# A change to a kernel

A Trainium2 kernel in raw Bass. Each change is traced through the code before it is run; then its result is given, and at the end why.

## The inputs

From the reference program:

~~~python
D_MODEL = 2048
BATCH = 1
SEQ = 256
DEPTH = 2
DEC_BATCH = 8
DEC_SEQ = 8
PAST_LEN = 2048
PAGE_SIZE = 128
N_MIXERS = 2
N_DELTA_LAYERS = (DEPTH + 1) // N_MIXERS
N_POOL_LAYERS = DEPTH // N_MIXERS
EXPAND = 2
D_INNER = EXPAND * D_MODEL
HEAD_DIM = 128
N_QK_HEADS = D_MODEL // HEAD_DIM
N_V_HEADS = D_INNER // HEAD_DIM
QK_DIM = N_QK_HEADS * HEAD_DIM
CONV_WIDTH = 4
CONV_DIM = 2 * QK_DIM + D_INNER
DELTA_IN_DIM = CONV_DIM + D_INNER + 2 * N_V_HEADS
CHUNK = 64
POOL_WINDOWS = (2, 4, 8, 16)
N_POOL_GROUPS = len(POOL_WINDOWS)
POOL_GROUP_DIM = D_INNER // N_POOL_GROUPS
POOL_BUF = max(POOL_WINDOWS) - 1
NORM_EPS = 1e-6
kernel_name = 'hybrid_gated_delta_pool_decoder_step'
_drawn_inputs = setup_inputs
def setup_inputs(seed: int = 0) -> dict:
    key = jax.random.key(seed)
    ks = jax.random.split(key, 20)
    f32 = jnp.float32
    nd, npl = N_DELTA_LAYERS, N_POOL_LAYERS
    dt = jnp.exp(jax.random.uniform(ks[7], (nd, N_V_HEADS), f32, np.log(1e-3), np.log(1e-1)))
    return {
        'x_prompt': jax.random.normal(ks[0], (BATCH, SEQ, D_MODEL), f32),
        'x_sample': jax.random.normal(ks[1], (DEC_BATCH, DEC_SEQ, D_MODEL), f32),
        'state_delta': 0.1 * jax.random.normal(ks[2], (nd, DEC_BATCH, N_V_HEADS, HEAD_DIM, HEAD_DIM), f32),
        'cache_conv': jax.random.normal(ks[3], (nd, DEC_BATCH, CONV_WIDTH - 1, CONV_DIM), f32),
        'cache_pool': jax.random.normal(ks[4], (npl, DEC_BATCH, POOL_BUF, D_INNER), f32),
        'norm_w': 1.0 + 0.02 * jax.random.normal(ks[5], (DEPTH, D_MODEL), f32),
        'final_norm_w': 1.0 + 0.02 * jax.random.normal(ks[6], (D_MODEL,), f32),
        'delta_w_in': jax.random.normal(ks[8], (nd, D_MODEL, DELTA_IN_DIM), f32) * D_MODEL ** -0.5,
        'delta_conv_w': jax.random.normal(ks[9], (nd, CONV_WIDTH, CONV_DIM), f32) * CONV_WIDTH ** -0.5,
        'delta_a_log': jnp.log(jax.random.uniform(ks[10], (nd, N_V_HEADS), f32, 1.0, 16.0)),
        'delta_dt_bias': dt + jnp.log(-jnp.expm1(-dt)),
        'delta_o_norm_w': 1.0 + 0.02 * jax.random.normal(ks[11], (nd, HEAD_DIM), f32),
        'delta_w_out': jax.random.normal(ks[12], (nd, D_INNER, D_MODEL), f32) * D_INNER ** -0.5,
        'pool_w_in': jax.random.normal(ks[13], (npl, D_MODEL, 2 * D_INNER), f32) * D_MODEL ** -0.5,
        'pool_w_group': jax.random.normal(ks[14], (npl, N_POOL_GROUPS, POOL_GROUP_DIM, POOL_GROUP_DIM), f32) * POOL_GROUP_DIM ** -0.5,
        'pool_scale': 1.0 + 0.02 * jax.random.normal(ks[15], (npl, D_INNER), f32),
        'pool_w_out': jax.random.normal(ks[16], (npl, D_INNER, D_MODEL), f32) * D_INNER ** -0.5,
    }
def setup_inputs(seed=0):
    import zlib
    import numpy as np
    out = dict(_drawn_inputs(seed))
    spreads = {}
    factors = {'final_norm_w': 2.789, 'delta_o_norm_w': 4.822, 'pool_scale': 6.801}
    for name, (base, spread) in spreads.items():
        noise = np.random.default_rng([zlib.crc32(name.encode()), seed]).standard_normal(out[name].shape)
        drawn = base * np.exp(spread * noise) if base else spread * noise
        out[name] = __import__('jax').numpy.asarray(drawn.astype(out[name].dtype))
    for name, factor in factors.items():
        out[name] = (out[name] * factor).astype(out[name].dtype)
    return out
~~~

## The kernel

This version passes the check below. Parts that the changes do not touch are left out, as marked.

~~~python
import concourse.bass as bass
from concourse import mybir
P = 128
NPT, NSEQ, SLEN = 256, 8, 8
T = NPT + NSEQ * SLEN
DM, DI = 2048, 4096
KT = DM // P
NH = DM // P
QKV = 2 * DM + DI
TAPS = 4
SW = SLEN + TAPS - 1
S_AT = NPT + TAPS - 1
# ... lines 13 to 15 left out
NG = len(WINDOWS)
# ... lines 17 to 20 left out
EPS = 1e-6
NEG = -1e30
TILE_LEVELS = 5
BL = 32
# ... lines 25 to 32 left out
POOL = OUT_A + 64
OUT_B = POOL + 40 * NG
EARLY = 6
J_POOL = 16
# ... lines 37 to 39 left out
EGL = 30
def build(nc, x_prompt, x_sample, state_delta, cache_conv, cache_pool, norm_w, final_norm_w, delta_w_in,
          delta_conv_w, delta_a_log, delta_dt_bias, delta_o_norm_w, delta_w_out, pool_w_in, pool_w_group,
          pool_scale, pool_w_out, y_prompt, y_sample, new_sd_p, new_cc_p, new_cp_p, new_sd_s, new_cc_s, new_cp_s):
    def place(at, name, shape, dt=F32):
        size = 1 if dt == U8 else 4
        for n in shape:
            size *= n
        t = nc.alloc_sbuf_tensor_at(name, [P] + list(shape), dt, offset=at[0])
        at[0] += (size + 31) // 32 * 32
        return t
# ... lines 51 to 58 left out
    ident = place(m, "ident", [P])
    ones = place(m, "ones", [P])
# ... lines 61 to 65 left out
    vecs = place(m, "vecs", [96])
    convw = place(m, "convw", [NH, 4, TAPS])
    table = place(m, "table", [NH, 50])
    small = place(m, "small", [64])
# ... lines 70 to 113 left out
    pc = place(a, "pc", [TILE_LEVELS - 1, 5, BL])
# ... lines 115 to 117 left out
    ht = place(g, "ht", [KT, T])
    xtok = place(g, "xtok", [3, DM])
# ... lines 120 to 124 left out
    crow = place(g, "crow", [2, P])
    lv = place(g, "lv", [TILE_LEVELS, BL])
    tri_p = place(g, "tri_p", [P])
    tri_s = place(g, "tri_s", [P])
    blk_s = place(g, "blk_s", [P])
    shift = place(g, "shift", [P])
    gvec = place(g, "gvec", [2, 32])
    graw = place(e, "graw", [3, 64])
    gtail = place(e, "gtail", [64])
    gfeat = place(e, "gfeat", [T])
    gt = place(e, "gt", [3, 32])
    gy = place(e, "gy", [3, 32])
    ge = place(e, "ge", [3, 32])
    gg = place(e, "gg", [3, 32])
    gcs = place(e, "gcs", [3, 32])
    gsb = place(e, "gsb", [NSEQ, 32])
    gct = place(e, "gct", [80])
    gcr = place(e, "gcr", [P])
    c = [shared + KT * T * 4]
    bhi = place(c, "bhi", [KT, T], F32R)
    blo = place(c, "blo", [KT, T], F32R)
# ... lines 146 to 152 stand in the diff
    s2z = place(w, "s2z", [8, T])
    ubuf = place(w, "ubuf", [2, PW])
    ws_a = place(w, "ws_a", [2, PW])
    ws_b = place(w, "ws_b", [2, PW])
    pooled = place(w, "pooled", [2, T])
    ztanh = place(w, "ztanh", [2, T])
    cp_in = place(w, "cp_in", [256])
    cp_out = place(w, "cp_out", [256])
    ptail = place(w, "ptail", [2, 79])
    rcount = place(w, "rcount", [NG, PB + 1])
    rb2 = place(w, "rb2", [T])
    assert g[0] <= kept
    assert max(a[0], g[0], c[0], w[0]) <= nc.sbuf_usable_end
    assert c[0] <= w[0] - T * 4 and y[0] <= m[0]
    ps = nc.alloc_psum_tensor("ps", [P, 8, 512], F32)
    D0, D1, D2, D3 = (ps[:, n, :] for n in (4, 5, 6, 7))
    ht_dram = nc.dram_tensor("ht_save", (P, KT * T), F32, kind="Internal").ap()
    gc_dram = nc.dram_tensor("gc_rows", (NH * 5, P), F32, kind="Internal").ap()
    sems = {}
    def E(name):
        if name not in sems:
            sems[name] = nc.alloc_semaphore(name)
        return sems[name]
# ... lines 176 to 183 left out
    def blocks(v, n):
        return v.rearrange("p (u c) -> p u c", u=n)
# ... lines 186 to 196 left out
    def kq_blocks(m, half):
        at = (2 * m + half) * P
# ... lines 199 to 213 left out
    def one_block(slot, w3, k0, c1):
        dst = wraw[:, slot, :].rearrange("p (k c) -> p k c", k=PK)
        return ((dst[:, 0:2, :], w3[:, k0:k0 + 2, bass.ds(c1, 256)]),
                (dst[:, 2:4, :], w3[:, k0 + 2:k0 + 4, bass.ds(c1, 256)]))
# ... lines 218 to 226 left out
    def k_tile(slot, k_w, hi, lo, k_x, pair, first, last, halves=(0, 1)):
        mm = nc.tensor.matmul
        for h in halves:
            w = slice(256 * k_w + P * h, 256 * k_w + P * h + P)
            o = ps[:, 2 * pair + h, 0:T]
            mm(o, whi[:, slot, w], hi[:, k_x, :], start=first, stop=False)
            mm(o, whi[:, slot, w], lo[:, k_x, :], start=False, stop=False)
            done = mm(o, wlo[:, slot, w], hi[:, k_x, :], start=False, stop=last)
        return done
    X_BANKS = (4, 5, 6, 7, 1)
    BY_ACT = (0, 2, 4, 6) + tuple(range(8, KT))
    BY_DVE = (1, 3, 5, 7)
    def tile_bank(k):
        return ps[:, X_BANKS[k % 5], :]
    def tile_kept(eng, k):
        if k in BY_ACT:
            eng.wait_ge(E("act_tiles"), BY_ACT.index(k) + 1)
        else:
            eng.wait_ge(E("dve_tiles"), BY_DVE.index(k) + 1)
    sq_tok = convout[:].rearrange("p n c -> p (n c)")
    def delta_sp(sp):
        def two_blocks(slot, k0, c1, c2):
            dst = wraw[:, slot, :].rearrange("p (k c) -> p k c", k=PK)
            return ((dst[:, :, 0:P], w_in[:, k0:k0 + PK, bass.ds(c1, P)]),
# ... lines 251 to 267 left out
        def cache_rows(i):
            cc = cache_conv[0].rearrange("b r c -> (b r) c")
            for q, c0 in enumerate((i * P, i * P + DM, i * 256 + 2 * DM, i * 256 + (2 * DM + P))):
                sp.dma_start(cc_in[32 * q:32 * q + 24, :], cc[:, bass.ds(c0, P)]).then_inc(E("cc_landed"), 16)
        def head_piece(i, n, j):
            load(sp, n + j, j % 4, two_blocks(j, PK * j, i * P, i * P + DM) if j < 4 else
                 one_block(j % 4, w_in, PK * (j % 4), i * 256 + (2 * DM if j < 8 else QKV)))
# ... lines 275 to 292 left out
        def cache_store(i):
            sp.wait_ge(E("cc_out"), i + 1)
            s_rows, p_rows = new_cc_s[0].rearrange("b r c -> (b r) c"), new_cc_p[0, 0]
            for q, c0 in enumerate((i * P, i * P + DM, i * 256 + 2 * DM, i * 256 + (2 * DM + P))):
                sp.dma_start(s_rows[:, bass.ds(c0, P)], cc_out[32 * q:32 * q + 24, :]).then_inc(E("cc_dma"), 16)
                sp.dma_start(p_rows[:, bass.ds(c0, P)], cc_out[32 * q + 24:32 * q + 27, :]).then_inc(E("cc_dma"), 16)
# ... lines 299 to 339 left out
        early = ht[:, 0:EARLY, :].rearrange("p k t -> p (k t)")
# ... lines 341 to 356 left out
        sp.dma_start(ht[:, EARLY:KT, :].rearrange("p k t -> p (k t)"), ht_dram[:, EARLY * T:KT * T]
                     ).then_inc(E("ht_in"), 16)
        states_out(NH - 1)
    def delta_pool(pool):
        gp = nc.gpsimd
        for t in (ident, mask_p, tri_p, blk_s):
            gp.memset(t[:], 0.0 if t in (ident, mask_p) else 1.0).then_inc(E("consts"), 1)
        gp.memset(ones[:], 1.0).then_inc(E("consts"), 1)
# ... lines 365 to 372 left out
        keep_where(ident[:], ident[:], 0, [[-1, P]], 1, 1.0, ALU.not_equal).then_inc(E("ident"), 1)
# ... lines 374 to 380 left out
        pool.wait_ge(E("ident"), 1)
        for h in range(2):
            gp.tensor_copy(shift[:, 64 * h:64 * h + 64], ident[:, 64:P]).then_inc(E("consts"), 1)
# ... lines 384 to 389 left out
        for step in range(3):
            for k in range(TILE_LEVELS):
                b = 1 << k
                n = 16 // b
                for h in range(4):
                    r = slice(BL * h, BL * h + BL)
# ... lines 396 to 412 left out
        for h in range(4):
            r = slice(BL * h, BL * h + BL)
            unit = ident[r, BL * h:BL * h + BL].rearrange("p (o c) -> p o c", o=1)
            gp.tensor_copy(x0[r, :, :], unit.to_broadcast([BL, 5, BL])).then_inc(E("consts"), 1)
            pool.wait_ge(E("consts"), 66 + 2 * h)
            gp.tensor_copy(pc[r, :, :, :].rearrange("p k u c -> p (k u) c"), unit.to_broadcast([BL, 20, BL])).then_inc(E("consts"), 1)
# ... lines 419 to 424 left out
        def decay_hidden(i):
# ... lines 426 to 430 left out
            gp.tensor_tensor(dec_t[:, 4, :], dec[:, 4, :], hide_s[:], ALU.add).then_inc(E("hidden"), 1)
# ... lines 432 to 442 left out
        def delta(n, next_hidden):
# ... lines 444 to 451 left out
            gp.tensor_tensor(dmask[:], seqmask[:, 0:4], seqmask[:, 4:8], ALU.add).then_inc(E("d_mask"), 1)
# ... lines 453 to 465 left out
            gp.tensor_tensor(small[:, 40:41], ones[:, 0:1], ones[:, 0:1], ALU.mult).then_inc(E("pool_round"), 1)
# ... lines 467 to 469 left out
    def delta_act(act):
        sc = nc.scalar
        def tile(k):
            act.wait_ge(E("tiles_t"), k + 1)
            sc.activation(ht[:, k, :], tile_bank(k)[:, 0:T], ACT.Copy).then_inc(E("act_tiles"), 1)
        act.wait_ge(E("consts"), 8)
        sc.activation(small[:, 63:64], ones[:, 0:1], ACT.Sqrt)
        for m, rows in enumerate((P, P, 64)):
            act.wait_ge(E(f"x_in{m}"), 16)
            sc.activation(sq_x[0:rows, DM * m:DM * m + DM], xtok[0:rows, m, :], ACT.Square,
                          accum_out=small[0:rows, 3 + m:4 + m]).then_inc(E("sumsq"), 1)
        tile(0)
        act.wait_ge(E("ms"), 1)
        sc.activation(small[:, 6:8], small[:, 0:2], ACT.Sqrt)
        sc.activation(small[0:64, 8:9], small[0:64, 2:3], ACT.Sqrt).then_inc(E("rms"), 1)
# ... lines 485 to 489 left out
        for k in range(KT):
# ... lines 491 to 495 left out
            if k == 8:
                act.wait_ge(E("act_tiles"), 12)
                act.wait_ge(E("dve_tiles"), 4)
                act.dma_start(ht_dram, ht[:].rearrange("p k t -> p (k t)")).then_inc(E("ht_saved"), 16)
            act.wait_ge(E("xnorm"), k + 1)
# ... lines 501 to 508 left out
        sc.activation(gt[:], graw[:, :, 0:32], ACT.Tanh, scale=0.5).then_inc(E("g_act"), 1)
# ... lines 510 to 512 left out
        sc.activation(ge[:], ge[:], ACT.Exp, scale=-1.0).then_inc(E("g_act"), 1)
# ... lines 514 to 538 left out
        def z_evac(i, used):
# ... lines 540 to 544 left out
            sc.activation(zraw[:, 1, :], ps[:, 1, 0:T], ACT.Copy).then_inc(E("z_evac"), 1)
# ... lines 546 to 574 left out
        def silus(i):
# ... lines 576 to 578 left out
            sc.activation(silu[:, 0:2, :], convout[:, 0:2, :], ACT.Tanh, scale=0.5).then_inc(E("tanh"), 1)
            sc.activation(silu[:, 2:4, :], convout[:, 2:4, :], ACT.Tanh, scale=0.5).then_inc(E("tanh"), 1)
# ... lines 581 to 587 left out
        def branch_hi(ch):
            sc.activation(xhi[:, 4 * ch:4 * ch + 4, :], branch[:, 4 * ch:4 * ch + 4, :], ACT.Copy).then_inc(E("b_hi"), 1)
        def delta(n, split, cached, store, next_silus, quarter, v_next, tail_next):
# ... lines 591 to 612 left out
            sc.activation(gate[:], zraw[:], ACT.Tanh, scale=0.5).then_inc(E("z_tanh"), 1)
# ... lines 614 to 629 left out
            for k in range(1, TILE_LEVELS + 1):
                units = 5 if k < S_LEVELS else 4
                if k == TILE_LEVELS:
                    act.wait_ge(E("lp5"), n)
                    sc.activation(p5[:], blocks(D0[:, 0:P], 4), ACT.Copy).then_inc(E("p5"), 1)
                    split(8)
                act.wait_ge(E("lxt"), (n - 1) * 5 + k)
                if k == 1:
                    sc.activation(yc[:], blocks(D1[:, 0:160], 5), ACT.Copy).then_inc(E("y1"), 1)
# ... lines 639 to 648 left out
                if k in (2, 3):
                    for q in range(6) if k == 2 else range(6, 16):
                        last = sc.activation(s_s[:, q // 2, q % 2, :], s_s[:, q // 2, q % 2, :], ACT.Copy,
                                             scale=cur[:, EGL + 4 + q:EGL + 5 + q])
# ... lines 653 to 658 left out
            sc.activation(p6[0:64, :, :], blocks(D0[0:64, 0:256], 4), ACT.Copy).then_inc(E("p6"), 1)
# ... lines 660 to 663 left out
            sc.activation(ym[0:64, 0:4, 64:P], blocks(D1[0:64, 0:256], 4), ACT.Copy).then_inc(E("y6"), 1)
            act.wait_ge(E("u_ps"), n * 2 - 1)
            sc.activation(u_m[:], blocks(D1[:, 0:384], 3), ACT.Copy).then_inc(E("u_sb"), 1)
# ... lines 667 to 671 left out
            sc.activation(s_p[:], blocks(D0[:, 0:256], 2), ACT.Copy).then_inc(E("s0"), 1)
# ... lines 673 to 675 left out
            sc.activation(u_m[:, 0:2, :], blocks(D2[:, 0:256], 2), ACT.Copy).then_inc(E("u_sb"), 1)
# ... lines 677 to 683 left out
            sc.activation(small[:, 60:61], ones[:, 0:1], ACT.Copy).then_inc(E("act_round"), 1)
# ... lines 685 to 703 left out
        sc.activation(small[:, 61:62], ones[:, 0:1], ACT.Copy).then_inc(E("act_round"), 1)
# ... lines 705 to 716 left out
    def delta_dve(dve):
        v = nc.vector
        def tile(k):
            dve.wait_ge(E("tiles_t"), k + 1)
            v.tensor_copy(ht[:, k, :], tile_bank(k)[:, 0:T]).then_inc(E("dve_tiles"), 1)
# ... lines 722 to 724 left out
        v.tensor_scalar(small[0:64, 2:3], small[0:64, 5:6], 1.0 / DM, EPS, ALU.mult, ALU.add).then_inc(E("ms"), 1)
        dve.wait_ge(E("rms"), 1)
        v.reciprocal(small[:, 9:11], small[:, 6:8])
        v.reciprocal(small[0:64, 11:12], small[0:64, 8:9]).then_inc(E("rinv"), 1)
        dve.wait_ge(E("rinv"), 1)
        dve.wait_ge(E("ident"), 1)
        for m, rows in enumerate((P, P, 64)):
# ... lines 732 to 738 left out
        v.tensor_scalar(vecs[:, V_SCALE:V_O + 1], ps[:, 0, 320 + V_SCALE:321 + V_O], 0.5, None, ALU.mult).then_inc(E("vecs"), 1)
        v.tensor_copy(rb[:], ps[:, 0, 0:T]).then_inc(E("rb"), 1)
        dve.wait_ge(E("rb"), 1)
        dve.wait_ge(E("vecs"), 1)
        def conv_table():
# ... lines 744 to 749 left out
            last.then_inc(E("vecs"), 1)
# ... lines 751 to 754 left out
        for k in range(KT):
# ... lines 756 to 758 left out
            v.scalar_tensor_tensor(sq[:, k % 4, :], ht[:, k, :], vecs[:, k:k + 1], rb[:], ALU.mult, ALU.mult
                                   ).then_inc(E("xnorm"), 1)
# ... lines 761 to 768 left out
        v.tensor_copy(gfeat[:], ps[:, 3, 0:T]).then_inc(E("g_in"), 1)
# ... lines 770 to 781 left out
        v.tensor_tensor(gy[:], graw[:, :, 32:64], gvec[:, 1:2, :].to_broadcast([P, 3, 32]), ALU.add).then_inc(E("g_in"), 1)
# ... lines 783 to 792 left out
        v.scalar_tensor_tensor(gg[:], gy[:], 0.0, ge[:], ALU.max, ALU.add).then_inc(E("g_vec"), 1)
# ... lines 794 to 803 left out
        v.tensor_scalar(ge[:], gt[:], 0.25, 0.25, ALU.mult, ALU.add).then_inc(E("g_vec"), 1)
# ... lines 805 to 820 left out
        v.tensor_scalar(blocks(gct[:], NH), table[:, :, GC:GC + 5], -1.0, None, ALU.mult).then_inc(E("g_vec"), 1)
# ... lines 822 to 832 left out
        def conv(i, half, j):
            done = i * 16 + 8 * half
            if j == 0:
                dve.wait_ge(E("next"), i + 1)
                dve.wait_ge(E("cc_evac"), i + 1)
                dve.wait_ge(E("v_evac" if half else "qk_evac"), i + 1)
# ... lines 839 to 854 left out
        def branch_lo(ch):
            dve.wait_ge(E("b_hi"), ch + 1)
            v.tensor_tensor(xlo[:, 4 * ch:4 * ch + 4, :], branch[:, 4 * ch:4 * ch + 4, :],
                            xhi[:, 4 * ch:4 * ch + 4, :].bitcast(F32), ALU.subtract).then_inc(E("b_lo"), 1)
# ... lines 859 to 864 left out
        def delta(n, d, split, conv_next, weights_next, decays_next, silus_next, quarter):
# ... lines 866 to 876 left out
            v.tensor_scalar(small[:, 3:6], small[:, 57:60], 4 * EPS, None, ALU.add).then_inc(E("sums"), 1)
            v.tensor_copy(k_tok[:], blocks(D1[:, 0:384], 3)).then_inc(E("k_tok"), 1)
# ... lines 879 to 881 left out
            v.reciprocal(small[:, 21:24], small[:, 3:6]).then_inc(E("r2"), 1)
# ... lines 883 to 895 left out
            v.tensor_scalar(small[:, 0:3], small[:, 54:57], float(P), 4 * P * EPS, ALU.mult, ALU.add).then_inc(E("sums"), 1)
# ... lines 897 to 923 left out
            v.scalar_tensor_tensor(gate[:], gate[:], 1.0, zraw[:], ALU.add, ALU.mult).then_inc(E("gate"), 1)
            split(3)
            for k in range(1, TILE_LEVELS + 1):
                units = 5 if k < S_LEVELS else 4
                if k < TILE_LEVELS:
                    dve.wait_ge(E("c_all"), 1)
                    dve.wait_ge(E(f"lp{k}"), n)
                    v.copy_predicated(half_blocks(pc[:, k - 1, 0:units, :], k, 1),
                                      level[:, k:k + 1, 0:16].rearrange("p o (j b) -> p o j b", b=1 << k).to_broadcast(
                                          [P, units, 16 >> k, 1 << k]), packed(D0, units, k)).then_inc(E(f"p{k}"), 1)
# ... lines 934 to 954 left out
                else:
                    dve.wait_ge(E("lx"), n)
                    v.tensor_copy(xm[BL:64, :, 0:BL], blocks(D2[BL:64, 0:P], 4)).then_inc(E("x5"), 1)
# ... lines 958 to 993 left out
            def states(q):
# ... lines 995 to 997 left out
                v.tensor_tensor(w, blocks((D0, D1, D2, D3)[q], 4), w, ALU.add).then_inc(E("ss_sum"), 1)
            conv_next(1, 3)
            dve.wait_ge(E("osq"), n * 5)
            v.tensor_scalar(small[:, 24:29], small[:, 48:53], 1.0 / P, EPS, ALU.mult, ALU.add).then_inc(E("osum_sb"), 1)
# ... lines 1002 to 1020 left out
        for half in range(2):
# ... lines 1022 to 1027 left out
        v.tensor_copy(small[:, 62:63], ones[:, 0:1]).then_inc(E("dve_round"), 1)
        with dve.Fori(1, NH) as i:
            delta(i, i - 1, lambda j, i=i: split_lo(dve, i * 12 + (HEADS + LEAD + j), (LEAD + j) % 4),
                  lambda half, j, i=i: conv(i, half, j), lambda i=i: conv_weights(i), lambda i=i: decay_exponents(i),
                  lambda i=i: silus(i), None)
        def early_job(j):
# ... lines 1034 to 1036 left out
            v.tensor_tensor(tiles, ps[:, 2 * (j % 2):2 * (j % 2) + 2, 0:T], tiles, ALU.add).then_inc(E(f"free{j % 2}"), 1)
# ... lines 1038 to 1042 left out
        for pair in range(2):
            v.tensor_copy(small[:, 14 + pair:15 + pair], ones[:, 0:1]).then_inc(E(f"free{pair}"), 1)
# ... lines 1045 to 1047 left out
    def delta_pe(pe):
        mm = nc.tensor.matmul
# ... lines 1050 to 1052 left out
        pe.wait_ge(E("ident"), 1)
# ... lines 1054 to 1069 left out
        for k in range(KT):
# ... lines 1071 to 1075 left out
            tr(b[:, 2 * P:T], xtok[0:64, 2, P * k:P * k + P], ident[0:64, 0:64]).then_inc(E("tiles_t"), 1)
            if k == 4:
                pe.wait_ge(E("rows_in"), 128)
                tr(ps[:, 0, 320:321 + V_O], vrow[0:V_O + 1, :], ident[0:V_O + 1, 0:V_O + 1])
                for h in range(2):
                    last = tr(ps[:, 2, P * h:P * h + P], crow[:, h, :], ident[:])
            if k == 6:
                pe.wait_ge(E("consts"), 8)
                pe.wait_ge(E("diag"), 1)
                for m, rows in enumerate((P, P, 64)):
                    last = one(ps[:, 0, P * m:P * m + rows], ones[0:rows, :], diag[0:rows, P * m:P * m + rows])
# ... lines 1087 to 1090 left out
        def project(i, at, count):
            for p in range(at, at + count):
                job, k = p // KT, p % KT
                n = i * 12 + (HEADS + p // PK)
                if k == 0 and not isinstance(i, int):
                    pe.wait_ge(E(("z_evac", "v_evac", "qk_evac")[job]), i if job < 2 else i + 1)
                if k == 0 and not isinstance(i, int) and job == 1:
                    pe.wait_ge(E("squares"), i * 2)
                if k == 0 and isinstance(i, int) and job == 2:
# ... lines 1100 to 1103 left out
                if job < 2 or k < KT - 2:
                    last = k_tile(slot, k % PK, xhi, xlo, k, job % 2, k == 0, k == KT - 1)
                elif k == KT - 1:
                    for h in range(2):
                        for kk in (KT - 2, KT - 1):
                            last = k_tile(slot, kk % PK, xhi, xlo, kk, job % 2, False, kk == KT - 1, (h,))
# ... lines 1110 to 1113 left out
        def cache_in(i, bank):
            tr(bank[:, 384:512], cc_in[:], ident[:]).then_inc(E("cc_t"), 1)
        def cache_out(i):
            pe.wait_ge(E("tail"), i + 1)
            pe.wait_ge(E("ident"), 1)
            tr(D3[:, 0:P], tail[:].rearrange("p n c -> p (n c)"), ident[:]).then_inc(E("cc_o"), 1)
        project(0, 0, 8)
        pe.wait_ge(E("g_in"), 1)
        for q, c0 in enumerate((0, P, T - P)):
            last = tr(D0[:, P * q:P * q + P], gfeat[:, c0:c0 + P], ident[:])
# ... lines 1124 to 1130 left out
        cache_in(0, D0)
        pe.wait_ge(E("vecs"), 2)
# ... lines 1133 to 1136 left out
        for q in range(3):
            one(D2[:, 96 + 32 * q:128 + 32 * q], (ones if q < 2 else blk_s)[:], gg[:, q, :])
        one(D3[:, 0:256], ones[0:64, :], gsb[0:64, :, :].rearrange("p b h -> p (b h)")).then_inc(E("g_pe"), 1)
        project(0, 20, 8)
        pe.wait_ge(E("g_vec"), 8)
        tr(D1[0:80, 0:P], gct[:], ident[:]).then_inc(E("g_pe"), 1)
# ... lines 1143 to 1149 left out
        one(D2[:, 0:1], ident[:], ones[:, 0:1]).then_inc(E("pe_round"), 1)
        def delta(n, fill, first, cached_landed, cached_in, cached_out, cached_gone):
# ... lines 1152 to 1155 left out
            tr(D1[:, 0:P], silu[:, 1, 0:P], ident[:])
            tr(D1[:, P:2 * P], silu[:, 1, P:2 * P], ident[:])
            tr(D1[:, 2 * P:3 * P], samp[:, 1, :], ident[:]).then_inc(E("qkv_ps"), 1)
# ... lines 1159 to 1161 left out
            tr(D3[:, 3 * P:4 * P], samp[:, 2, :], ident[:])
            for u in range(4):
                last = tr(D0[:, P * u:P * u + P], silu[:, 2 + u // 2, P * (u % 2):P * (u % 2) + P], ident[:])
            last.then_inc(E("qkv_ps"), 1)
            for u in range(3):
                last = tr(ps[:, 2, P * u:P * u + P], q_t[u], ident[:])
# ... lines 1168 to 1174 left out
            def turned(dst0, dst1, src, name, samples):
                for u in range(5 if samples else 4):
                    o = dst0[:, P * u:P * u + P] if u < 4 else dst1[:, 0:P]
                    last = tr(o, src[:, u, :], ident[:])
                last.then_inc(E(name), 1)
            G = [(slice(h, h + BL), h) for h in range(0, P, BL)]
            def states_part(part):
# ... lines 1182 to 1184 left out
                for b in range(4):
                    for j in range(4):
                        h, q = j % 2, j // 2
                        at = (2 * part + h) * P + 32 * b
                        last = mm(D3[32 * j:32 * j + 32, 256 + P * part:384 + P * part], kq_m[:, at:at + 32],
# ... lines 1190 to 1193 left out
            for k in range(1, TILE_LEVELS + 1):
                units = 5 if k < S_LEVELS else 4
                pe.wait_ge(E("ident"), 1)
                pe.wait_ge(E(f"y{k - 1}"), n)
                for u in range(units):
                    for r, h in G:
                        if k < TILE_LEVELS:
                            last = one(D0[r, 16 * u:16 * u + 16].rearrange("p (j b) -> p j b", b=1 << k),
                                       lmat[r, u, h:h + BL], half_block(yc[r, u, :], k, 1))
                        elif h % 64:
                            last = one(D0[h - BL:h, BL * u:BL * u + BL], lmat[r, u, h - BL:h], yc[r, u, :])
# ... lines 1205 to 1207 left out
                pe.wait_ge(E("ident"), 1)
# ... lines 1209 to 1211 left out
                for u in range(units):
                    for r, h in G:
                        if k == 1:
                            last = one(D1[r, BL * u:BL * u + BL], x[r, u, :], pc[r, 0, u, :])
                        elif k < TILE_LEVELS:
                            last = one(D1[r, 16 * u:16 * u + 16].rearrange("p (j b) -> p j b", b=1 << k),
                                       x[r, u, :], half_block(pc[r, k - 1, u, :], k, 1))
# ... lines 1219 to 1229 left out
            pe.wait_ge(E("ident"), 1)
            pe.wait_ge(E("y5"), n)
            for u in range(4):
                last = one(D0[0:64, 64 * u:64 * u + 64], lmat[64:P, u, 0:64], ym[64:P, u, 64:P])
            last.then_inc(E("lp6"), 1)
            fill(1)
            pe.wait_ge(E("ident"), 1)
# ... lines 1237 to 1253 left out
            one(D0[:, 0:256], k_tok[:, 0, :], ud[:].rearrange("p v c -> p (v c)")).then_inc(E("sp_ps"), 1)
# ... lines 1255 to 1268 left out
            for q, u in enumerate((1, 3)):
                last = one(D0[:, P * q:P * q + P], a_t[:, u, :], u_m[:, q, :])
# ... lines 1271 to 1279 left out
            for j, bank in enumerate((D0, D1, D2, D3)):
                r = slice(32 * j, 32 * j + 32)
                last = one(bank, k_tok[r, 2, :], udm[r, :, :].rearrange("p b c -> p (b c)"))
# ... lines 1283 to 1286 left out
            turned(D0, D1, o_m, "pe_round", True)
            fill(None)
        def beside(i):
            at = [0]
            def fill(count):
                count = 48 - at[0] if count is None else count
                project(i, at[0], count)
                at[0] += count
            return fill
        with pe.Fori(1, NH) as i:
            fill = beside(i)
# ... lines 1298 to 1307 left out
        def beside_last():
            at = [0]
            def fill(count):
                count = 48 - at[0] if count is None else count
                for p in range(at[0], at[0] + count):
                    job, k = p // KT, p % KT
                    if k == 0:
                        pe.wait_ge(E(f"free{job % 2}"), job // 2 + 1)
                        if job == 1:
# ... lines 1317 to 1320 left out
                    last = k_tile((p // PK) % 4, k % PK, xhi, xlo, k, job % 2, k == 0, k == KT - 1)
                    if k % PK == PK - 1:
                        last.then_inc(E("w_used"), 1)
                at[0] += count
            return fill
        delta(NH, beside_last(), 0, lambda: None, lambda: None, lambda: None, lambda: None)
    def norm_root(act, r):
        act.wait_ge(E("ms"), r + 1)
        nc.scalar.activation(rb2[:], rb2[:], ACT.Sqrt).then_inc(E("rms"), 1)
    def norm_scale(dve, r):
        dve.wait_ge(E("ssum"), r)
        nc.vector.tensor_scalar(rb2[:], D0[:, 0:T], 1.0 / DM, EPS, ALU.mult, ALU.add).then_inc(E("ms"), 1)
        dve.wait_ge(E("rms"), r + 1)
        nc.vector.reciprocal(rb2[:], rb2[:]).then_inc(E("rinv"), 1)
        dve.wait_ge(E("rinv"), r + 1)
    def out_sp(sp, r, first, w3):
        for half in range(2):
            with sp.Fori((4, 0)[half] if r == 1 else 1 - half, 8) as j:
                for pc in range(4):
                    load(sp, j * 4 + (first + 32 * half + pc), pc, one_block(pc, w3, KT * half + PK * pc, j * 256))
        if r == 1:
# ... lines 1342 to 1354 stand in the diff
    def out_pool(pool, r):
        for j in range(1, 7):
            pool.wait_ge(E("sqp"), 8 * (r - 1) + j + 1)
# ... lines 1358 to 1363 stand in the diff
            for pc in range(count):
                split_hi(act, n + (first + LEAD + pc), (LEAD + pc) % 4)
        def branch_hi(ch):
            sc.activation(bhi[:, 4 * ch:4 * ch + 4, :], branch[:, KT + 4 * ch:KT + 4 * ch + 4, :], ACT.Copy
                          ).then_inc(E("b_hi"), 1)
        def square(j):
            act.wait_ge(E(f"free{j % 2}"), (job0 + 8) // 2 + j // 2 + 2)
            if j >= 3:
                act.wait_ge(E("sq_sum"), 6 * (r - 1) + j - 2)
            elif r == 2:
                act.wait_ge(E("ssum"), 1)
# ... lines 1375 to 1380 stand in the diff
        if r == 1:
            splits(12, 4)
        else:
            with act.Fori(0, 4) as j:
                splits(j * 4, 4)
        for j in range(4, 8):
            splits(4 * j, 4)
            if j == 4 and r == 1:
                for e in ("pe", "dve", "pool"):
                    act.wait_ge(E(f"{e}_round"), NH + 1)
                act.wait_ge(E("delta_out"), 48 * NH + 16)
            if j == 4 and r == 2:
                for pair in range(2):
                    act.wait_ge(E(f"free{pair}"), job0 // 2 + 1)
# ... lines 1395 to 1410 stand in the diff
            for pc in range(count):
                split_lo(dve, n + (first + LEAD + pc), (LEAD + pc) % 4)
        def branch_lo(ch):
            dve.wait_ge(E("b_hi"), 8 * (r - 1) + 4 + ch + 1)
            v.tensor_tensor(blo[:, 4 * ch:4 * ch + 4, :], branch[:, KT + 4 * ch:KT + 4 * ch + 4, :],
                            bhi[:, 4 * ch:4 * ch + 4, :].bitcast(F32), ALU.subtract).then_inc(E("b_lo"), 1)
        def residual(half, j):
            if half == 1:
                dve.wait_ge(E(f"free{j % 2}"), job0 // 2 + j // 2 + 2)
            dve.wait_ge(E("w_used"), first + 32 * half + 4 * j + 4)
            dve.wait_ge(E("ht_in"), 32)
            tiles = ht[:, 2 * j:2 * j + 2, :]
            v.tensor_tensor(tiles, ps[:, 2 * (j % 2):2 * (j % 2) + 2, 0:T], tiles, ALU.add).then_inc(E(f"free{j % 2}"), 1)
        def next_x(j):
            for k in range(2 * j, 2 * j + 2):
                dve.wait_ge(E("x_hi"), KT + k + 1)
                v.scalar_tensor_tensor(xlo[:, k, :], ht[:, k, :], vecs[:, KT + k:KT + k + 1], xhi[:, k, :].bitcast(F32),
                                       ALU.mult, ALU.subtract).then_inc(E("x_lo"), 1)
        for j in range(3 if r == 1 else 0, 8):
            splits(4 * j, 4)
            if j >= 4:
                branch_lo(j - 4)
            residual(0, j)
        for j in range(8):
            splits(32 + 4 * j, 2 if r == 2 and j == 7 else 4)
            if r == 1 and j > 0:
                next_x(j - 1)
            residual(1, j)
# ... lines 1439 to 1453 stand in the diff
                pe.wait_ge(E("b_lo"), 8 * (r - 1) + 4 * half + pc + 1)
# ... lines 1455 to 1460 stand in the diff
                job(3, 1, half)
            with pe.Fori(2 if half == 0 and r == 1 else 0, 4 if half == 0 else 3) as i:
                for jb in range(2):
                    pe.wait_ge(E(f"free{jb}"), i + (job0 // 2 + 4 * half + 1))
                    job(i * 2 + jb, jb, half)
# ... lines 1466 to 1486 stand in the diff
        nc.tensor.matmul(D0[:, 0:T], ones[:], sqp[:, 1, 1, :], start=False, stop=True).then_inc(E("ssum"), 1)
    def z_cols(gi, t):
        return t * 256 + (1024 * gi + DI)
    def mix_sp(sp):
        sp.dma_start(new_cp_s[0, :, 0:PB - SLEN, :], cache_pool[0, :, SLEN:PB, :]).then_inc(E("cp_dma"), 16)
        cp = cache_pool[0].rearrange("b r c -> (b r) c")
        for gi in range(NG):
            base = POOL + 40 * gi
            wg = pool_w_group[0, gi].rearrange("(k p) c -> p k c", p=P)
            def cached_and_z(t):
                sp.wait_ge(E("cp_t"), t + (4 * gi + 1))
                sp.dma_start(cp_in[0:NSEQ * PB, :], cp[:, bass.ds(t * 256 + 1024 * gi, 256)]).then_inc(E("cp_landed"), 16)
                for pc in range(4):
                    load(sp, t * 8 + (base + 4 + pc), pc, one_block(pc, pw_in, PK * pc, z_cols(gi, t)))
            with sp.Fori(0, 3) as t:
                cached_and_z(t)
                for pc in range(4):
                    load(sp, t * 8 + (base + 8 + pc), pc, one_block(pc, pw_in, PK * pc, t * 256 + (1024 * gi + 256)))
            cached_and_z(3)
            for q in range(8):
                load(sp, base + 32 + q, q % 4, one_block(q % 4, wg, PK * (q % 2), 256 * (q // 2)))
            for pc in range(4):
                c1 = 1024 * (gi + 1) if gi + 1 < NG else 0
                load(sp, base + 40 + pc, pc, one_block(pc, pw_in if gi + 1 < NG else pw_out, PK * pc, c1))
# ... lines 1511 to 1518 left out
    def mix_act(act):
        sc = nc.scalar
        for c, name in enumerate(("ptail", "cp_out")):
            sc.activation(small[:, 8 + c:9 + c], ones[:, 0:1], ACT.Copy).then_inc(E(name), 1)
        def tile(gi, t):
# ... lines 1524 to 1530 left out
            sc.activation(pool_strips(ubuf, 0, PB), blocks(D1[:, 0:256], 2)[:, :, 0:NSEQ * PB].rearrange(
                "p n (b r) -> p n b r", b=NSEQ), ACT.Copy).then_inc(E("strips"), 1)
            split(3)
            if gi == 0 and isinstance(t, int):
                norm_root(act, 1)
# ... lines 1536 to 1554 left out
            sc.activation(ztanh[:], s2z[:, bass.ds(t * 2, 2), :], ACT.Tanh, scale=0.5).then_inc(E("ztanh"), 1)
        for gi in range(NG):
# ... lines 1557 to 1561 left out
            for q in range(8):
                split_hi(act, base + 32 + LEAD + q, (LEAD + q) % 4)
                if gi == NG - 1 and q % 2 == 1:
                    ch = q // 2
                    act.wait_ge(E("w_used"), base + 32)
                    sc.activation(xhi[:, 4 * ch:4 * ch + 4, :], branch[:, 4 * ch:4 * ch + 4, :], ACT.Copy).then_inc(E("b_hi"), 1)
    def mix_dve(dve):
        v = nc.vector
        for c, name in enumerate(("pooled", "s2z", "p_lo")):
            v.tensor_copy(small[:, 1 + c:2 + c], ones[:, 0:1]).then_inc(E(name), 1)
        def tile(gi, t):
# ... lines 1573 to 1579 left out
            if gi == 0 and isinstance(t, int):
                norm_scale(dve, 1)
            dve.wait_ge(E("w_used"), t * 8 + (base + 4))
            dve.wait_ge(E("ptail"), t + (g4 + 1))
            v.tensor_tensor(ubuf[:, :, PB:PS_AT], ps[:, 0:2, 0:NPT],
                            rb2[:, 0:NPT].rearrange("p (o c) -> p o c", o=1).to_broadcast([P, 2, NPT]), ALU.mult)
            for h in range(2):
                last = v.tensor_tensor(pool_strips(ubuf, PB, SLEN)[:, h], ps[:, h, NPT:T].rearrange("p (b s) -> p b s", s=SLEN),
                                       rb2[:, NPT:T].rearrange("p (b s) -> p b s", s=SLEN), ALU.mult)
# ... lines 1589 to 1593 left out
            for a in range(adds):
# ... lines 1595 to 1598 left out
                v.tensor_tensor(dst[:, :, 0:n], src[:, :, 0:n], src[:, :, (1 << a):(1 << a) + n], ALU.add
# ... lines 1600 to 1625 left out
            v.tensor_tensor(s2, ps[:, 2:4, 0:T], rb2[:].rearrange("p (o c) -> p o c", o=1).to_broadcast([P, 2, T]), ALU.mult
                            ).then_inc(E("zs"), 1)
            dve.wait_ge(E("zs"), t + (g4 + 1))
            v.tensor_copy(small[:, 0:1], ones[:, 0:1]).then_inc(E("free1"), 1)
            dve.wait_ge(E("ztanh"), t + (g4 + 1))
            v.scalar_tensor_tensor(s2, ztanh[:], 1.0, s2, ALU.add, ALU.mult).then_inc(E("s2z"), 1)
        for gi in range(NG):
# ... lines 1633 to 1637 left out
            for jb in range(4):
                for q in (2 * jb, 2 * jb + 1):
                    split_lo(dve, base + 32 + LEAD + q, (LEAD + q) % 4)
                if gi == NG - 1:
                    dve.wait_ge(E("b_hi"), 8 + jb + 1)
                    v.tensor_tensor(xlo[:, 4 * jb:4 * jb + 4, :], branch[:, 4 * jb:4 * jb + 4, :],
                                    xhi[:, 4 * jb:4 * jb + 4, :].bitcast(F32), ALU.subtract).then_inc(E("b_lo"), 1)
                dve.wait_ge(E("w_used"), base + 32 + 2 * jb + 2)
                for h in range(2):
                    k = 8 * gi + 2 * jb + h
                    last = v.scalar_tensor_tensor(branch[:, k, :], ps[:, 2 * (jb % 2) + h, 0:T],
                                                  vecs[:, V_SCALE + k:V_SCALE + k + 1], s2z[:, 2 * jb + h, :],
                                                  ALU.mult, ALU.mult)
                last.then_inc(E(f"free{jb % 2}"), 1)
    def mix_pe(pe):
        for c, name in enumerate(("cp_t", "cp_o")):
            nc.tensor.matmul(D3[:, c:c + 1], ident[:], ones[:, 0:1], start=True, stop=True).then_inc(E(name), 1)
        def tile(gi, t):
            base, g4, job = POOL + 40 * gi, 4 * gi, J_POOL // 2 + 6 * gi
            def pieces(q, count, pair):
                for pc in range(q, q + count):
                    pe.wait_ge(E("w_lo"), t * 8 + (base + pc + 1))
                    if gi == 0:
                        pe.wait_ge(E("x_lo"), KT + 4 * (pc % 4) + 4)
                    for k in range(4):
                        kk = 4 * (pc % 4) + k
                        last = k_tile(pc % 4, k, xhi, xlo, kk, pair, kk == 0, kk == KT - 1)
                    last.then_inc(E("w_used"), 1)
            pe.wait_ge(E("free0"), t + (job + 1))
            pieces(0, 2, 0)
            if gi == 0 and isinstance(t, int):
                last_squares(pe, 1)
            pe.wait_ge(E("cp_landed"), t * 16 + (64 * gi + 16))
            pe.wait_ge(E("ptail"), t + (g4 + 1))
            for h in range(2):
                last = nc.tensor.transpose(D1[:, P * h:P * h + NSEQ * PB], cp_in[0:NSEQ * PB, P * h:P * h + P],
                                           ident[0:NSEQ * PB, 0:NSEQ * PB])
            last.then_inc(E("cp_t"), 1)
            pieces(2, 2, 0)
            pe.wait_ge(E("free1"), t + (job + 1))
# ... lines 1678 to 1680 left out
            for h in range(2):
                last = nc.tensor.transpose(D2[0:79, P * h:P * h + P], ptail[:, h, :], ident[:])
            last.then_inc(E("cp_o"), 1)
            pieces(6, 2, 1)
        for gi in range(NG):
            base, g4, job = POOL + 40 * gi, 4 * gi, J_POOL // 2 + 6 * gi
# ... lines 1687 to 1691 left out
            for jb in range(4):
                pe.wait_ge(E(f"free{jb % 2}"), job + 4 + jb // 2 + 1)
                for pc in range(2):
                    pe.wait_ge(E("w_lo"), base + 32 + 2 * jb + pc + 1)
                    for k in range(4):
                        kk = 4 * pc + k
                        last = k_tile((2 * jb + pc) % 4, k, phi, plo, kk, jb % 2, kk == 0, kk == 7)
# ... lines 1699 to 1733 left out
_OUTS = ((1, NPT, DM), (NSEQ, SLEN, DM), (1, 1, 2 * NH, P, P), (1, 1, TAPS - 1, QKV), (1, 1, PB, DI),
# ... lines 1735 to 1751 left out
~~~

## The check

Each version is built for the chip and then run in the instruction-level simulator with its race detector on. The run must end, and the outputs must be finite and agree with the reference within bounds. A version can fail by a data race, a semaphore race, a deadlock, NaN or inf, wrong values, a read of memory that it has not written, or a refusal by the build. The simulator fills memory that was never written with NaN and refuses most reads of bytes that still belong to an earlier tile.

## Change 1, to the kernel above

~~~diff
--- before.py
+++ after.py
@@ -146,7 +146,6 @@
     sqp = place(c, "sqp", [2, 2, T])
     sacc = place(c, "sacc", [2, T])
     ytok = place(y, "ytok", [3, DM])
-    xn = place(y, "xn", [4, T])
     w = [shared + KT * T * 4]
     phi = place(w, "phi", [8, T], F32R)
     plo = place(w, "plo", [8, T], F32R)
@@ -1342,13 +1341,14 @@
             for pc in range(4):
                 load(sp, first + 64 + pc, pc, one_block(pc, pw_in, PK * pc, 0))
         else:
-            for ch in range(4):
-                c = slice(512 * ch, 512 * ch + 512)
-                sp.wait_ge(E("y_tiles"), 4 * ch + 4)
-                for g_ in range(2):
-                    sp.dma_start(y_prompt[0, P * g_:P * g_ + P, c], ytok[:, g_, c]).then_inc(E("rows_out"), 16)
-                sp.dma_start(y_sample.rearrange("b s c -> (b s) c")[:, c], ytok[0:64, 2, c]).then_inc(E("rows_out"), 16)
-            sp.wait_ge(E("rows_out"), 12 * 16)
+            act0, dve0 = len(BY_ACT), len(BY_DVE)
+            for name, count, g, c0, c1 in (("dve_tiles", dve0 + 5, 1, 0, 1024), ("act_tiles", act0 + 4, 0, 0, 1536),
+                                           ("dve_tiles", dve0 + 7, 1, 1024, DM), ("act_tiles", act0 + 5, 0, 1536, DM),
+                                           ("dve_tiles", dve0 + 8, 2, 0, 1024), ("act_tiles", act0 + 7, 2, 1024, DM)):
+                sp.wait_ge(E(name), count)
+                y = y_prompt[0, P * g:P * g + P, :] if g < 2 else y_sample.rearrange("b s c -> (b s) c")
+                sp.dma_start(y[:, c0:c1], ytok[0:64 if g == 2 else P, g, c0:c1]).then_inc(E("rows_out"), 16)
+            sp.wait_ge(E("rows_out"), 6 * 16)
             sp.wait_ge(E("cc_dma"), 128 * NH)
             sp.wait_ge(E("delta_out"), 48 * NH + 16)
             sp.wait_ge(E("cp_dma"), 32 * NH + 16)
@@ -1358,6 +1358,13 @@
             if j > 1:
                 pool.wait_ge(E("sq_sum"), 6 * (r - 1) + j - 1)
             nc.gpsimd.tensor_tensor(sacc[:], sacc[:], sqp[:, j % 2, :, :], ALU.add).then_inc(E("sq_sum"), 1)
+    Y_BANKS = (5, 6, 7, 2, 3)
+    def y_rows(n):
+        s, g = n // 3, n % 3
+        rows = 64 if g == 2 else P
+        return ytok[0:rows, g, 512 * s:512 * s + 512], ps[0:rows, Y_BANKS[n % 5], :]
+    def y_scale(g):
+        return small[0:64 if g == 2 else P, 9 + g:10 + g]
     def out_act(act, r, first, job0):
         sc = nc.scalar
         def splits(n, count):
@@ -1375,6 +1382,15 @@
                 act.wait_ge(E("cp_dma"), 32 * NH + 16)
             to = sqp[:, j % 2, :, :] if j else sacc[:]
             sc.activation(to, ht[:, 2 * j:2 * j + 2, :], ACT.Square).then_inc(E("sqp"), 1)
+        def weighted(j):
+            act.wait_ge(E("sqp"), 8 + j + 1)
+            for k in range(2 * j, 2 * j + 2):
+                sc.activation(ht[:, k, :], ht[:, k, :], ACT.Copy, scale=vecs[:, 2 * KT + k:2 * KT + k + 1]
+                              ).then_inc(E("xnorm"), 1)
+        def y_tile(n, scale=1.0):
+            act.wait_ge(E("tiles_t"), KT + n + 1)
+            to, bank = y_rows(n)
+            sc.activation(to, bank, ACT.Copy, scale=scale).then_inc(E("act_tiles"), 1)
         def next_x(j):
             for k in range(2 * j, 2 * j + 2):
                 sc.activation(xhi[:, k, :], ht[:, k, :], ACT.Copy, scale=vecs[:, KT + k:KT + k + 1]).then_inc(E("x_hi"), 1)
@@ -1395,16 +1411,24 @@
             branch_hi(j - 4)
         for j in range(8):
             splits(32 + 4 * j, 2 if r == 2 and j == 7 else 4)
+            if r == 2 and j == 7:
+                sc.activation(small[:, 63:64], ones[:, 0:1], ACT.Sqrt)
+                y_tile(0)
             square(j)
             if r == 1:
                 next_x(j)
+            else:
+                weighted(j)
         if r == 2:
-            norm_root(act, r)
-            for k in range(KT):
-                act.wait_ge(E("tiles_t"), KT + k + 1)
-                sc.activation(ytok[:, 0:2, P * k:P * k + P], blocks(ps[:, k % 4, 0:256], 2), ACT.Copy)
-                sc.activation(ytok[0:64, 2, P * k:P * k + P], ps[0:64, k % 4, 256:384], ACT.Copy
-                              ).then_inc(E("y_tiles"), 1)
+            y_tile(4)
+            act.wait_ge(E("ms"), 3)
+            sc.activation(small[:, 6:9], small[:, 0:3], ACT.Sqrt).then_inc(E("rms"), 1)
+            y_tile(6)
+            act.wait_ge(E("rinv"), 3)
+            sc.activation(ytok[:, 0, 0:1536], ytok[:, 0, 0:1536], ACT.Copy, scale=y_scale(0)).then_inc(E("act_tiles"), 1)
+            y_tile(9, y_scale(0))
+            y_tile(8, y_scale(2))
+            y_tile(11, y_scale(2))
     def out_dve(dve, r, first, job0):
         v = nc.vector
         def splits(n, count):
@@ -1439,15 +1463,45 @@
         if r == 1:
             next_x(7)
         if r == 2:
-            norm_scale(dve, r)
-            for k in range(KT):
-                if k >= 4:
-                    dve.wait_ge(E("tiles_t"), KT + k - 3)
-                v.scalar_tensor_tensor(xn[:, k % 4, :], ht[:, k, :], vecs[:, KT * r + k:KT * r + k + 1], rb2[:],
-                                       ALU.mult, ALU.mult).then_inc(E("xnorm"), 1)
+            def y_tile(n, scale=1.0):
+                dve.wait_ge(E("tiles_t"), KT + n + 1)
+                to, bank = y_rows(n)
+                v.tensor_scalar(to, bank, scale, None, ALU.mult).then_inc(E("dve_tiles"), 1)
+            def y_part(g):
+                rows = ytok[0:64 if g == 2 else P, g, 0:1024]
+                v.tensor_scalar(rows, rows, y_scale(g), None, ALU.mult).then_inc(E("dve_tiles"), 1)
+            for n in (1, 2, 3):
+                y_tile(n)
+            dve.wait_ge(E("ssum"), 2)
+            v.tensor_scalar(small[:, 0:2], ps[:, 0:2, 0], 1.0 / DM, EPS, ALU.mult, ALU.add)
+            v.tensor_scalar(small[0:64, 2:3], D0[0:64, 0:1], 1.0 / DM, EPS, ALU.mult, ALU.add).then_inc(E("ms"), 1)
+            y_tile(5)
+            dve.wait_ge(E("rms"), 3)
+            v.reciprocal(small[:, 9:12], small[:, 6:9]).then_inc(E("rinv"), 1)
+            dve.wait_ge(E("rinv"), 3)
+            y_part(1)
+            y_tile(7, y_scale(1))
+            y_tile(10, y_scale(1))
+            dve.wait_ge(E("act_tiles"), len(BY_ACT) + 2)
+            y_part(2)
     def out_pe(pe, r, first, job0):
         mm = nc.tensor.matmul
-        def job(j, jb, half):
+        Y_FREE = {5: ("act_tiles", 1), 6: ("dve_tiles", 1), 7: ("dve_tiles", 2), 8: ("dve_tiles", 3),
+                  9: ("act_tiles", 2), 10: ("dve_tiles", 4), 11: ("act_tiles", 3)}
+        def turn(n):
+            s, g = n // 3, n % 3
+            pe.wait_ge(E("xnorm"), KT + 4 * s + 4)
+            if n == 3:
+                pe.wait_ge(E("free1"), job0 // 2 + 9)
+            if n in Y_FREE:
+                name, count = Y_FREE[n]
+                pe.wait_ge(E(name), count + (len(BY_ACT) if name == "act_tiles" else len(BY_DVE)))
+            rows = 64 if g == 2 else P
+            b = ps[0:rows, Y_BANKS[n % 5], :]
+            for q in range(4):
+                last = nc.tensor.transpose(b[:, P * q:P * q + P], ht[:, 4 * s + q, P * g:P * g + rows], ident[:])
+            last.then_inc(E("tiles_t"), 1)
+        def job(j, jb, half, beside=None):
             hi, lo = ((xhi, xlo), (bhi, blo))[half]
             for pc in range(4):
                 pe.wait_ge(E("w_lo"), j * 4 + (first + 32 * half + pc + 1))
@@ -1455,6 +1509,14 @@
                 for k in range(4):
                     last = k_tile(pc, k, hi, lo, 4 * pc + k, jb, pc + k == 0, pc + k == 6)
                 last.then_inc(E("w_used"), 1)
+                if pc == 2 and beside:
+                    beside()
+        sum_groups = ((P, 0, 0), (P, 1, 1), (64, 2, 4))
+        def early_sums():
+            pe.wait_ge(E("sq_sum"), 12)
+            for n, m, bank in sum_groups:
+                for q in range(2):
+                    mm(ps[0:n, bank, 0:1], sacc[:, q, P * m:P * m + n], ones[:, 0:1], start=q == 0, stop=False)
         for half in range(2):
             if half == 0 and r == 1:
                 pe.wait_ge(E("free1"), job0 // 2 + 2)
@@ -1466,21 +1528,21 @@
         pe.wait_ge(E("free0"), job0 // 2 + 4 + 4)
         job(6, 0, 1)
         pe.wait_ge(E("free1"), job0 // 2 + 4 + 4)
-        job(7, 1, 1)
+        job(7, 1, 1, early_sums if r == 2 else None)
+        if r == 2:
+            for n in range(6):
+                turn(n)
+            pe.wait_ge(E("sqp"), 16)
+            for n, m, bank in sum_groups:
+                for q in range(2):
+                    last = mm(ps[0:n, bank, 0:1], sqp[:, 1, q, P * m:P * m + n], ones[:, 0:1], start=False, stop=q == 1)
+            last.then_inc(E("ssum"), 1)
+            for n in range(6, 12):
+                turn(n)
+            return
         pe.wait_ge(E("sq_sum"), 6 * r)
         mm(D0[:, 0:T], ones[:], sacc[:, 0, :], start=True, stop=False)
         mm(D0[:, 0:T], ones[:], sacc[:, 1, :], start=False, stop=False)
-        if r == 2:
-            last_squares(pe, r)
-            for k in range(KT):
-                pe.wait_ge(E("xnorm"), k + KT + 1)
-                if k >= 4:
-                    pe.wait_ge(E("y_tiles"), k - 3)
-                b = ps[:, k % 4, :]
-                x = xn[:, k % 4, :]
-                nc.tensor.transpose(b[:, 0:P], x[:, 0:P], ident[:])
-                nc.tensor.transpose(b[:, P:2 * P], x[:, P:2 * P], ident[:])
-                nc.tensor.transpose(b[0:64, 2 * P:3 * P], x[:, 2 * P:T], ident[:]).then_inc(E("tiles_t"), 1)
     def last_squares(pe, r):
         pe.wait_ge(E("sqp"), 8 * r)
         nc.tensor.matmul(D0[:, 0:T], ones[:], sqp[:, 1, 0, :], start=False, stop=False)
~~~

### Trace

**Step 1: hunks.**
- Tiles: `xn` leaves region y. `ytok` stays.
- `out_sp`, r=2: six stores in place of twelve, gated by `dve_tiles` and `act_tiles` instead of `y_tiles`. `rows_out` target is 96.
- Helpers: `Y_BANKS = (5, 6, 7, 2, 3)`, `y_rows(n)`, and `y_scale(g)` = `small` column 9+g.
- `out_act` helpers: `weighted(j)` scales `ht` in place and increments `xnorm`. `y_tile(n)` copies a bank to `ytok` and increments `act_tiles`.
- `out_act` tail: y_tile 0 before square(7), then 4, a Sqrt on `small[:, 0:3]`, 6, an in-place scale of `ytok[:, 0, 0:1536]`, then 9, 8, 11.
- `out_dve` tail: y_tiles 1, 2, 3, mean squares from banks 0, 1, 4, y_tile 5, reciprocal, y_part(1), 7, 10, y_part(2).
- `out_pe`: `turn(n)` makes four transposes per bank; `early_sums` runs inside job 7; the sums go to column 0 of banks 0, 1 and 4.

**Step 2: early_sums and banks 0 and 1.** Job 6 leaves its product in banks 0 and 1, and `residual(1, 6)` reads it on the Vector engine. Can `early_sums` overwrite it? It waits `sq_sum` >= 12, which is Pool's add for j=6. That add needs `sqp` >= 15, so square(6), and square(6) waits on `free0` at `(job0 + 8) // 2 + 5`, raised by residual(1, 6). The chain closes it.

Is there a cycle? PE stops after piece 62 of job 7. The Scalar engine reaches square(6) before `splits(60, 2)`, and the Vector engine reaches residual(1, 6) before its own. Piece 62 needs both splits, so both are already past. No cycle.

**Step 3: accumulation.** Each sum begins `start=q == 0` in its own bank (0, 1, 4). It is finished by `start=False` matmuls after `sqp` >= 16. Between them PE writes banks 2 and 3 (job 7) and 5, 6, 7, 2, 3, 5 (turns 0 to 5). The Trainium skill's PSUM page says that a first matmul clears bits only in its own bank, so banks 0, 1 and 4 keep theirs. `sacc` holds squares of j=0..6 and `sqp[:, 1]` those of j=7, so the sum is complete. Squares are taken before `weighted` scales `ht`, since `weighted(j)` waits `sqp` >= 8+j+1.

**Step 4: turns.** Turn 0 waits `xnorm` >= KT+4 (weighted 0 and 1), turn 3 KT+8, turn 9 KT+16. Bank reuse, by `Y_FREE`:
- n=5 bank 5, reader y0: `act_tiles` +1, correct.
- n=6 bank 6, y1: `dve_tiles` +1. n=7, y2: +2. n=8 bank 2, y3: +3.
- n=9 bank 3, y4: `act_tiles` +2. n=10, y5: `dve_tiles` +4. n=11, y6: `act_tiles` +3.

The bases are 12 and 4, the lengths of `BY_ACT` and `BY_DVE`. Bank 2 for n=3 waits `free1` at job0//2+9, the same count that square(7) needs, so residual(1, 7) is done. All counts agree.

**Step 5: deadlock.** y0 stands ahead of square(7) on the Scalar queue and needs turn 0, which needs only job 7 and weighted 1. Turn 5 needs y0. `ssum` needs square(7), hence residual(1, 7), hence job 7. y4 needs turn 4; y5 needs turn 5, before `ssum`. y6 needs turn 6, issued after `ssum`, and turn 6 needs only y1. Turn 11 needs y6, which precedes y11. Everything advances.

**Step 6: `small` columns.** `small[0:64, 2:3]` is written on 64 rows, yet Sqrt reads `small[:, 0:3]` on 128. Are rows 64 to 127 of column 2 written? In `mix_dve`, `v.tensor_copy(small[:, 1 + c:2 + c], ones[:, 0:1])` writes columns 1, 2 and 3 in full with 1.0. Finite. Semaphores: `ms`, `rms` and `rinv` were each 2 after r=1, so 3 is right, and `ssum` goes to 2.

**Step 7: stores.** `dve_tiles` +5 is y_part(1) (y1, y2, y3, y5, part 1); +7 is y10; +8 is part 2. `act_tiles` +4 is the scaled group 0; +5 is y9; +7 is y11, with y8 before it. Regions: g=1 0:1024, g=0 0:1536, g=1 the rest, g=0 the rest, g=2 both halves. All of y is covered once, and 6*16 matches.

**Step 8: who wrote what the in-place scalings read.**
- `y_part(1)` reads tiles n=1 (Vector) and n=4 (Scalar). y4 precedes the Sqrt on the Scalar queue, whose `rms` the Vector engine awaits. Its own y1 precedes the reciprocal awaited through `rinv` >= 3. Ordered.
- `y_part(2)` reads n=2 and n=5, both Vector, both ahead of that reciprocal. Ordered; its `act_tiles` +2 wait adds nothing needed.
- Scalar's scaling of `ytok[:, 0, 0:1536]` reads n=0, n=3 and n=6. n=3 is Vector's, before `ms`. n=0 is far earlier, before the Sqrt.
- n=6 remains.

**Step 9: n=6.** The lines are:
`sc.activation(small[:, 6:9], small[:, 0:3], ACT.Sqrt).then_inc(E("rms"), 1)`
`y_tile(6)`
`act.wait_ge(E("rinv"), 3)`
`sc.activation(ytok[:, 0, 0:1536], ytok[:, 0, 0:1536], ...)`

`y_rows(6)` gives s=2, g=0, so `ytok[:, 0, 1024:1536]`. The following activation reads and rewrites those columns. Does `rinv` >= 3 imply that y6 has completed? `rinv` rises after the reciprocal, which follows `rms`, raised by the Sqrt that was issued before y6. So `rinv` can reach 3 while y6 is still waiting for turn 6 or is still in flight. y6's own completion is `act_tiles` = 15, and only PE (turn 11) waits for that value; the Scalar queue never does. The wait between the two is a sequencer instruction and is no completion.

**Step 10: does queue order cover it?** The Trainium skill's Scalar page says back-to-back ACTIVATEs overlap by about 93 ns, and its Vector page reports stale same-engine reads without a semaphore, a Scalar accumulator read as the next op's scale among them. In-order issue therefore does not order this write before this read. The kernel elsewhere waits on an engine's own increments for such pairs: Pool on `sq_sum` before the next `sacc` add, Vector on `zs` before reusing `s2`, and Scalar itself on `sqp` in `weighted`. y6 has no counterpart.

**Step 11: remaining places.** `ytok` is written earlier than before, now straight after job 7. What lies under region y is in lines left out. Splits and `branch_lo` are finished before job 7 ends. Operands are legal: PSUM reads by Vector and Scalar, fp32 per-partition scalars, and `ps[:, 0:2, 0]` as a strided read.

**Step 12: forecast.** Counts, banks and stores hold. The one hole is the Scalar engine's read and rewrite of `ytok[:, 0, 1024:1536]` with nothing ordering it after y_tile(6)'s write. It is present on every schedule, so the race detector is expected to report it first. The doubt left is whether the detector treats adjacent Scalar instructions as ordered.

Verdict before the run: it fails with a data race (chance of passing: 20 in 100).

### Result

The version failed with a data race.

~~~text
RaceCondition: Single-core race (core 0)
READ(ytok_132) without proper synchronization with prior op WRITE(ytok_132) which is Activation instruction #1849, but this READ is only synchronized with Activation instructions through #1848.
Prior Instruction I-3589 : ACT Activation wait:S[tiles_t]>=23 out=[dt.float32@ytok_132_set+1024:[[6144, 128], [1, 512]]] in=[dt.float32@ps_set+3072:[[4096, 128], [1, 512]], 0, 1, 0] func=ActivationFunctionType.Copy  update:S[act_tiles]++1
Current Instruction I-3591 : ACT Activation wait:S[rinv]>=3 out=[dt.float32@ytok_132_set:[[6144, 128], [1, 1536]]] in=[dt.float32@ytok_132_set:[[6144, 128], [1, 1536]], 0, dt.float32@small_65_set+9:[[64, 128], [1, 1]], 0] func=ActivationFunctionType.Copy  update:S[act_tiles]++1
~~~

## Trying a fix

Step 9 found this fault. The prior write, I-3589, is `y_tile(6)` into columns 1024 to 1535 of `ytok`; I-3591 is the scaling of 0 to 1535. Its `rinv` wait reaches only #1848. A wait for `act_tiles` >= 12 + 3 = 15 is missing.

~~~diff
--- before.py
+++ after.py
@@ -1425,4 +1425,5 @@
             sc.activation(small[:, 6:9], small[:, 0:3], ACT.Sqrt).then_inc(E("rms"), 1)
             y_tile(6)
+            act.wait_ge(E("act_tiles"), len(BY_ACT) + 3)
             act.wait_ge(E("rinv"), 3)
             sc.activation(ytok[:, 0, 0:1536], ytok[:, 0, 0:1536], ACT.Copy, scale=y_scale(0)).then_inc(E("act_tiles"), 1)
~~~

Tiles 0, 4 and 6 raise `act_tiles` from 12 to 15, so the new wait orders the write of tile 6 before the scaling. Turn 6 needs `dve_tiles` and nothing behind the new wait, so no cycle forms. The other scalings are ordered through `rms`, `ms` and `rinv`. The remaining risk is a second fault hidden by the first, such as one in what lies under `ytok`, in lines left out. Chance of passing: 86 in 100.

The patched version passed the check.

The run confirms the added wait for tile 6; it leaves open what a chip does, since the patched version was not run on one. It shows no second fault, so the forecast's worry about what lies under `ytok`, in lines left out, did not come true in this check. The patch cures the fault and keeps the whole change. It gives up the overlap of tile 6's write with the start of the scaling. The printed lines show no other place to mend.

## Why change 1 failed

The rule that decides is in the message: a read must be synchronized with its own engine's earlier write, and a count raised by an earlier instruction does not do that. The stale same-engine reads that the Trainium skill's Vector page reports on trn2 support it. Before the change the Scalar engine only wrote `ytok`; the stores read it after `y_tiles`, so no such pair existed.

Chip harm is unclear. The skill's Scalar page gives about 93 ns of overlap, while the reader reaches column 1024 only about 850 ns in at 0.833 ns per element. That suggests the bytes land in time, but it is no guarantee, and it was not run.

The trace in hindsight. The forecast was right, and by the real cause: steps 9 and 10 decide the case and hold.

One side remark is false. Step 5 says "turn 6 needs only y1", but `pe.wait_ge(E("xnorm"), KT + 4 * s + 4)` with s=2 also requires KT + 12. `weighted(4)` and `weighted(5)` supply it before y0 on the Scalar queue, so the deadlock verdict stands.

The result settles the doubt left in step 12: adjacent Scalar instructions are not taken as ordered. Step 11's question of what lies under region y rested on left-out lines; the patched version passes without changing that placement.

To carry over. When one engine writes a tile and later reads it, as in a rescaling in place, check that a wait between them covers that write's completion, by its own count or by that of a later compute instruction of the same engine, as the Sqrt's `rms` covers tile 4, or that an explicit drain stands between them; a handshake raised from an instruction issued before the write does not cover it.
